# A change to a kernel

A Trainium2 kernel in raw Bass. Each change is traced through the code before it is run; then its result is given, and at the end why.

## The inputs

From the reference program:

~~~python
D_MODEL = 1024
BATCH = 1
SEQ = 512
DEPTH = 1
D_MIX = D_MODEL
HEAD_DIM = 64
GDN_HEADS = (D_MIX // 2) // HEAD_DIM
GDN_WIDTH = GDN_HEADS * HEAD_DIM
CONV_K = 4
CHUNK = 64
SWA_Q_HEADS = (D_MIX // 2) // HEAD_DIM
SWA_KV_HEADS = 2
SWA_GROUP = SWA_Q_HEADS // SWA_KV_HEADS
SWA_Q_WIDTH = SWA_Q_HEADS * HEAD_DIM
SWA_KV_WIDTH = SWA_KV_HEADS * HEAD_DIM
WINDOW = 128
BLOCK = 128
ROPE_THETA = 10000.0
N_GROUPS = 4
EXPERTS_PER_GROUP = 8
N_EXPERTS = N_GROUPS * EXPERTS_PER_GROUP
TOP_K = 2
D_EXPERT = D_MODEL // 4
EPS = 1e-6
IN_WIDTHS = (GDN_WIDTH, GDN_WIDTH, GDN_WIDTH, GDN_WIDTH, GDN_HEADS, GDN_HEADS,
             SWA_Q_WIDTH, SWA_KV_WIDTH, SWA_KV_WIDTH)
IN_WIDTH = sum(IN_WIDTHS)
MIX_OUT_WIDTH = GDN_WIDTH + SWA_Q_WIDTH
HEAD_DIM_2 = 128
HEADS_PER_GROUP = 4
DILATED_GROUPS = ((128, 1), (512, 4), (2048, 16))
N_GROUPS_2 = 3
N_ATTN_HEADS = N_GROUPS_2 * HEADS_PER_GROUP
ATTN_QKV_WIDTH = N_ATTN_HEADS * HEAD_DIM_2
BAND_BLOCK = 128
LRU_WIDTH = D_MODEL
def setup_inputs(seed=0):
    out = dict(first_inputs(seed))
    for name, value in second_inputs(seed + 1).items():
        if name != "x":
            out[name + "_2"] = value
    return out
def setup_inputs(seed=0):
    import zlib
    import numpy as np
    out = dict(_drawn_inputs(seed))
    spreads = {}
    factors = {'q_norm': 5.17,
     'k_norm': 5.405,
     'sinks': 63.76,
     'b_group': 22.529,
     'b_router': 7.832,
     'lru_b_x_2': 8.0,
     'lru_b_a_2': 8.0,
     'ffn2_norm_post_2': 3.785}
    for name, (base, spread) in spreads.items():
        noise = np.random.default_rng([zlib.crc32(name.encode()), seed]).standard_normal(out[name].shape)
        drawn = base * np.exp(spread * noise) if base else spread * noise
        out[name] = __import__('jax').numpy.asarray(drawn.astype(out[name].dtype))
    for name, factor in factors.items():
        out[name] = (out[name] * factor).astype(out[name].dtype)
    return out
~~~

## The kernel

This version passes the check below. Parts that the changes do not touch are left out, as marked.

~~~python
from contextlib import ExitStack
import numpy as np
import concourse.bass as bass
from concourse import mybir
F32 = mybir.dt.float32
F32R = mybir.dt.float32r
I32 = mybir.dt.int32
U32 = mybir.dt.uint32
BF16 = mybir.dt.bfloat16
ALU = mybir.AluOpType
ACT = mybir.ActivationFunctionType
AX_X = mybir.AxisListType.X
P = 128
T = 512
D = 1024
NT = T // P
KD = D // P
HD = 64
H = 8
NPAIR = H // 2
# ... lines 21 to 24 left out
CAP = P
# ... lines 26 to 39 left out
def constants():
# ... lines 41 to 43 left out
    parts = {
# ... lines 45 to 54 left out
    for b in (1, 2, 4, 8, 16, 32):
        parts[f"level{b}"] = ((c // b) % 2 == 1) & ((p // b) == (c // b) - 1)
    k = np.arange(2 * P)[None, :]
    rel = p + P - k
    parts["window"] = np.where((rel >= 0) & (rel < P), 0.0, -BIG)
    parts["iota"] = np.broadcast_to(c, (P, P))
    parts["before"] = (p < c)
    half = HD // 2
    parts["inv_freq"] = np.broadcast_to(
        np.power(np.float32(10000.0), -np.arange(half, dtype=np.float32) / np.float32(half)), (P, half))
    parts["tie4"] = np.broadcast_to(N_GRP - np.arange(N_GRP), (P, N_GRP))
    parts["tie8"] = np.broadcast_to(EPG - np.arange(EPG), (P, EPG))
    parts["partition"] = p
    for g, dil in enumerate(DILATIONS):
# ... lines 69 to 74 left out
        parts[f"bucket{g}"] = onehot
    q = T // DILATIONS[2]
    parts["phase16"] = np.where((p // q) == (c // q), 0.0, -BIG)
    at, where = 0, {}
    for name, a in parts.items():
# ... lines 80 to 82 left out
    return np.ascontiguousarray(np.concatenate([np.asarray(a, np.float32) for a in parts.values()], 1)), where
NAMES = [
    "x", "c", "positions", "w_ada", "b_ada", "norm_mix", "w_in", "conv_w", "a_log", "dt_bias", "gdn_out_norm",
# ... lines 86 to 92 left out
def build(nc, a, const_dram, out):
    ctx = ExitStack()
    with ctx:
        memory = ctx.enter_context(ExitStack())
        def sb(name, shape, dt=F32):
            tensors.append((name, shape))
# ... lines 99 to 102 left out
        SUCCESSOR = {
# ... lines 104 to 116 left out
            "c_diff": ("g_U", v), "c_exp": ("g_Grow", v), "attn_ready": ("g_oroot", 2), "attn_turned": ("w_turned", 1 + NPAIR),
            "attnT_ready": ("w_kT", 1), "rec_ready": ("w_qk", 1),
            "m_sigmoids": ("g_roots", 1), "l_mixed": ("g_diff", v), "l_rec": ("g_decay", v),
# ... lines 120 to 126 stand in the diff
            "wo_high": ("h_high", 80 + KD), "wo_low": ("h_low", 16 + KD), "o_turned": ("wab_loaded", 16),
            "o_high": ("qkv_taken", 12), "o_low": ("g_scaled", 1), "p1_low_dve": ("brow_stored", 48), "out1_half": ("p1_low_dve", 52),
            "x1_new": ("rows_loaded", 128),
            "g_parts": ("brow_ps", 1), "g_normed": ("brow_ready", 1), "skv_taken": ("const_loaded", 16),
# ... lines 131 to 137 stand in the diff
        def S(name):
            if name in SUCCESSOR:
                return S(SUCCESSOR[name][0])
            if name not in sems:
                sems[name] = ctx.enter_context(nc.semaphore(name))
            return sems[name]
        tally = {}
        def nxt(e, name, by=1):
            key = (str(e.engine), name)
            tally[key] = tally.get(key, before(name)) + by
            e.wait_ge(S(name), tally[key])
# ... lines 149 to 154 left out
        ident, ones, eps = con("ident"), con("ones"), con("eps")
        one = con("one")
# ... lines 157 to 162 left out
        cact = sb("cact", [P, KD])
        rows = sb("rows", [P, 256])
# ... lines 165 to 174 left out
        for name, shape in tensors[:-1] + [("hid_high", [P, HID]), ("hid_low", [P, HID]), ("between", [P, HI_AT - 2 * HID]),
                                           ("hT_high", [P, KD * T])]:
            split[name] = typed.enter_context(nc.sbuf_tensor(name + "_split", shape, F32R))
        typed.close()
        for name, shape in tensors[:-1] + [("low_end", [P, 8192]), ("expert_out", [P, 8192]), ("small_end", [P, 2616]),
                                           ("places", [P, 4096]), ("h2_low", [P, 4096])]:
            view = ctx.enter_context(nc.sbuf_tensor(name + "_moe", shape, F32R))
            split.setdefault(name, view)
        bank = [ctx.enter_context(nc.psum_tensor(f"bank{i}", [P, 512], F32)) for i in range(8)]
        def region(at, width, pattern=None, base=None, **kw):
            r = (A if base is None else base)[:, at:at + width]
            return r.rearrange(pattern, **kw) if pattern else r
        hflat = hT[:, :, :].rearrange("p k t -> p (k t)")
        ROWS = {}
        at = 0
# ... lines 190 to 193 left out
        def row(name):
            at, n = ROWS[name]
            return rows[:, at:at + n]
        SLOTS = []
        FIRST = {}
        def plan(name, sources):
            FIRST[name] = len(SLOTS)
            SLOTS.extend(sources)
        def t_slots(w, c0, c1):
            return [w[:, n:n + 256].rearrange("(k p) n -> p k n", p=P) for n in range(c0, c1, 256)]
# ... lines 204 to 208 left out
        w_ada, w_in, w_in2 = a["w_ada"][0], a["w_in"][0], a["w_in_2"][0]
# ... lines 210 to 234 left out
        P1 = list(range(FIRST["sq"], FIRST["z"] + 2))
# ... lines 236 to 238 left out
        def load(sp, first, count):
            for i in range(first, first + count):
                if i >= RING:
                    free = i - RING + 1
                    if (i - RING) in (P1[7], P1[8]):
                        free = P1[-1] + 1
                    sp.wait_ge(S("slots_used"), free)
                src = SLOTS[i]
                n = src.shape[-1]
                view = ring[:, i % RING, 0:src.shape[1] * n].rearrange("p (k n) -> p k n", n=n)
                sp.dma_start(view, src).then_inc(loaded[i % RING], 16)
# ... lines 250 to 256 left out
        wab = region(28752, KD * 16, "p (k n) -> p k n", n=16)
# ... lines 258 to 274 left out
        def sp_ada1(sp, first, count):
            for i in range(first, first + count):
                sp.dma_start(ada_w[:, i], w_ada[:, 256 * i:256 * i + 256].rearrange("(k p) n -> p k n", p=P))\
                  .then_inc(S(f"ada_loaded{i}"), 16)
        def sp_const(sp):
            sp.dma_start(K[:, n_first:n_keep], const_dram[:, n_first:n_keep]).then_inc(S("const_loaded"), 16)
# ... lines 281 to 283 left out
        def act_small(act):
            at, _ = WHERE["bucket0"]
            act.dma_start(buckets[0:33, :], const_dram[0:33, at:at + 1536]).then_inc(S("buckets_loaded"), 16)
            act.dma_start(btab[0:32, :], a["rel_bias_table_2"]).then_inc(S("buckets_loaded"), 16)
            at = 0
# ... lines 289 to 299 stand in the diff
            pe.transpose(bank[0][:, 0:120], vec1[0:120, :], ident[0:120, 0:120]).then_inc(S("vectors_turned"), 1)
            nxt(pe, "vectors2_loaded", 16 * len(VEC2))
            pe.transpose(bank[1][:, 0:88], vec2[0:88, :], ident[0:88, 0:88]).then_inc(S("vectors_turned"), 1)
# ... lines 303 to 307 left out
        def act_c(act):
            nxt(act, "columns_ready")
            at, n = col("c", VEC1)
# ... lines 311 to 345 stand in the diff
            s0, gain = (8, "norm_mix") if m0 == 0 else (32, "norm_ffn")
            at, n = col(gain, VEC1)
            dve.scalar_tensor_tensor(mod[:, s0:s0 + 8], mod[:, s0:s0 + 8], 1.0, cols1[:, at:at + n],
                                     ALU.add, ALU.mult)
            dve.drain().then_inc(S("mod_ready"), 1)
        def pe_ada2(pe, u):
            pe_ada2_turn(pe, u - 1)
            if u % 2 == 0:
                s = FIRST["ada2"] + u
                need(pe, s)
                w = slot_view(s, 256)
                for k in range(KD):
                    mm = pe.matmul(bank[7][0:1, 0:256], cact[:, k:k + 1], w[:, k, :], start=(k == 0),
                                   stop=(k == KD - 1))
                mm.then_inc(S("ada_ps"), 1)
        def act_ada2(act, u):
            if u % 2 == 0:
                nxt(act, "ada_ps")
                act.activation(ada_row[0:1, :], bank[7][0:1, 0:256], ACT.Copy).then_inc(S("ada_taken"), 1)
        def pe_ada2_turn(pe, u):
# ... lines 366 to 369 left out
            else:
                nxt(pe, "ada_acc")
            for j in range(2):
                c = slice(P * j, P * j + P)
                left, right = (ada_row[0:1, c], one[0:1, :]) if u % 2 == 0 else (ada_sum[:, u // 2 % 2, c], one)
                mm = pe.matmul(bank[7][:, 256 + 2 * u + j:257 + 2 * u + j], left, right, start=True, stop=True)
# ... lines 376 to 379 left out
        def dve_ada2_part(dve, u):
            i = u // 2
            s = FIRST["ada2"] + 2 * i + 1
            w = slot_view(s, 256)
            acc = ada_sum[:, i % 2, :]
            if u % 2 == 0:
                dve.wait_ge(loaded[s % RING], 16 * (s // RING + 1))
                if i >= 2:
                    dve.wait_ge(S("slots_used"), FIRST["ada2"] + 2 * i - 2)
                dve.tensor_scalar(acc, w[:, 0, :], cact[:, 0:1], None, ALU.mult)
            for k in range(1, 4) if u % 2 == 0 else range(4, KD):
                dve.drain()
                mm = dve.scalar_tensor_tensor(acc, w[:, k, :], cact[:, k:k + 1], acc, ALU.mult, ALU.add)
            mm.then_inc(S("ada_acc" if u % 2 else "ada_half"), 1)
        def dve_ada2(dve):
            nxt(dve, "ada_turned")
            dve_mod(dve, 16, 48, bank[7][:, 256:288])
# ... lines 397 to 402 left out
        def act_hT(act, scale, shift):
            nxt(act, "mod_ready")
            for k in range(KD):
                nxt(act, "x_turned")
                if k % 2 == 0:
                    act.activation(hT[:, k, :], bank[k][:, :], ACT.Identity, bias=shift[:, k:k + 1],
                                   scale=scale[:, k:k + 1])
                    act.drain()
                    act.activation(h_hi[:, k, :], hT[:, k, :], ACT.Copy).then_inc(S("h_high"), 1)
# ... lines 412 to 417 stand in the diff
                dve.reciprocal(ss[:, t:t + 1], rstd[:, t:t + 1])
                dve.drain()
                dve.tensor_scalar(xn[:, t, :], X[:, t, :], ss[:, t:t + 1], None, ALU.mult).then_inc(S("xn_ready"), 1)
        def dve_hT(dve, scale, shift):
            for k in range(KD):
                nxt(dve, "h_high")
                if k % 2:
                    nxt(dve, "x_turned", 2)
                    dve.tensor_scalar(hT[:, k, :], bank[k][:, :], scale[:, k:k + 1], shift[:, k:k + 1],
                                      ALU.mult, ALU.add)
# ... lines 428 to 440 stand in the diff
                mm = pe.transpose(bank[KD - 1][:, t * P:(t + 1) * P], xn1[:, t, (KD - 1) * P:KD * P], ident)
            mm.then_inc(S("x_turned"), 1)
        def pe_hT(pe):
# ... lines 444 to 453 left out
        xn1 = region(24656, 4096, "p (t n) -> p t n", n=D)
        junk1 = region(1024, D)
        convacc = region(23616, 2048, "p (b t) -> p b t", b=4)
        CONV_BANKS = (6, 7, 0, 1)
# ... lines 458 to 465 left out
        SKV, Z = FIRST["skv"], FIRST["z"]
# ... lines 467 to 476 left out
        def act_p1(act, s):
            n = SLOTS[s].shape[-1]
            act.wait_ge(loaded[s % RING], 16 * (s // RING + 1))
            if s >= Z:
                act.wait_ge(S("slots_used"), P1[7 + s - Z] + 1)
            elif s - 1 >= 4:
                old = s - 4 if s - 5 >= SKV else s - 5
                act.wait_ge(S("slots_used"), old + 1)
            if s == SKV:
                nxt(act, "wab_loaded", 16)
                act.activation(skv_hi[:, :, 256:272], wab, ACT.Copy)
            act.activation(p1_hi(s, n), slot_view(s, n), ACT.Copy).then_inc(S("p1_high"), 1)
        def p1_low(e, s, done):
            n = SLOTS[s].shape[-1]
            e.wait_ge(S("p1_high"), s + 1 + before("p1_high"))
            w = slot_view(s, n)
            parts = 1 if done == "p1_low_dve" else 4
            k = w.shape[1] // parts
            for q in range(parts):
                c = slice(q * k, q * k + k)
                i = e.tensor_tensor(p1_lo(s, n)[:, c, :], w[:, c, :], p1_hi(s, n)[:, c, :].bitcast(F32), ALU.subtract)
            if s == SKV:
                i = e.tensor_tensor(ab_lo, wab, skv_hi[:, :, 256:272].bitcast(F32), ALU.subtract)
            i.then_inc(S(done), 1)
        def need_low(pe, s):
            nxt(pe, "p1_low_dve" if s < SKV or s >= Z else "p1_low_pool")
        def pe_gemm_n(pe, s, banks, first=False):
            for half in range(2):
                need_low(pe, s + half)
# ... lines 506 to 514 stand in the diff
                        mm = three(pe, banks[t][:, :], (h_hi[:, k, c], h_lo[:, k, c]), [x[:, i, :] for x in w],
                                   k == 0, k == KD - 1)
                mm.then_inc(S("slots_used"), 1)
        def tokens(k, t):
# ... lines 519 to 524 stand in the diff
            for t in range(NT):
                c, b = slice(t * P, (t + 1) * P), bank[2 + t]
                for k in range(KD):
# ... lines 528 to 532 left out
            for i in range(NM // 2):
                s = FIRST["qkv"] + i
# ... lines 535 to 555 left out
        def pe_z(pe):
            nxt(pe, "qkv_taken", NT)
            pe_gemm_n(pe, FIRST["z"], bank[2:6])
        def act_proj1(act):
            act.activation(g_ea, row("a_log").unsqueeze(1).broadcast_to([P, NT, H]), ACT.Exp)
            for s in range(SKV, SKV + 3):
                act_p1(act, s)
# ... lines 563 to 568 left out
            for m in range(NM):
# ... lines 570 to 572 left out
                else:
                    act.wait_ge(S("slots_used"), FIRST["qkv"] + i + 1)
# ... lines 575 to 578 left out
                if j == 0 and i < 4:
                    act_p1(act, FIRST["qkv"] + i + 2)
                if m == NM - 3:
                    act_p1(act, Z)
                if m == NM - 1:
                    act_p1(act, Z + 1)
# ... lines 585 to 605 left out
        def dve_conv1(dve, m):
            at, _ = col("conv_w", VEC1)
            acc, src = convacc[:, m % 4, :], bank[CONV_BANKS[m % 4]]
# ... lines 609 to 616 left out
        def dve_proj1(dve):
            dve.wait_ge(S("slots_used"), FIRST["sq"] + 2)
# ... lines 619 to 622 left out
            dve.wait_ge(S("slots_used"), FIRST["skv"] + 1)
# ... lines 624 to 629 left out
            for m in range(NM):
# ... lines 631 to 641 left out
                if m == 9:
                    p1_low(dve, Z, "p1_low_dve")
# ... lines 644 to 646 left out
            p1_low(dve, Z + 1, "p1_low_dve")
        def dve_z(dve):
            dve.wait_ge(S("slots_used"), FIRST["z"] + 2)
# ... lines 650 to 652 left out
        def pe_qkv(pe, g, banks):
            nxt(pe, "silu_done", 4)
            for t in range(NT):
                for m in range(4):
                    mm = pe.transpose(bank[banks[t]][:, m * P:(m + 1) * P], convT[:, 4 * g + m, t * P:(t + 1) * P],
                                      ident)
                mm.then_inc(S("qkv_turned"), 1)
        def act_qkv(act, g, banks):
            for t in range(NT):
                nxt(act, "qkv_turned")
                act.activation(qkv[:, t, 512 * g:512 * g + 512], bank[banks[t]][:, :], ACT.Copy)\
# ... lines 664 to 666 left out
        def sm(at, width, pattern=None, **kw):
# ... lines 668 to 700 left out
        def dve_swa_sums(dve):
            nxt(dve, "w_squares")
            dve.tensor_reduce(w_ss[:, :, 0:H], squares_q.rearrange("p t (h e) -> p t h e", e=HD), AX_X, ALU.add)
# ... lines 704 to 709 stand in the diff
            shape = [P, NT, HD // 2]
            dve.tensor_tensor(ang, pos_f.unsqueeze(2).broadcast_to(shape),
                              con("inv_freq").unsqueeze(1).broadcast_to(shape), ALU.mult)
# ... lines 713 to 725 left out
        def pool_p1(pool):
            for s in range(SKV, Z):
                p1_low(pool, s, "p1_low_pool")
# ... lines 729 to 744 left out
        def dve_rope(dve, t):
            half = HD // 2
            for heads, src in ((H, sq4[:, t]), (2, sk3[:, t, :].rearrange("p (h e) -> p h e", e=HD))):
# ... lines 748 to 750 left out
                x1, x2 = src[:, :, 0:half], src[:, :, half:HD]
# ... lines 752 to 783 left out
        def dve_swa_turn(dve):
            nxt(dve, "w_turned")
            for j in range(NPAIR):
                nxt(dve, "w_turned")
                dve.tensor_copy(q_T[:, j, :], bank[Q_BANKS[j]][:, :]).then_inc(S("w_qT"), 1)
# ... lines 789 to 883 left out
        def act_swa(act):
# ... lines 885 to 902 left out
            def take(n):
                act.wait_ge(S("w_values"), NPAIR * (n + 1))
                act.activation(mixed[:, n, 512:1024], bank[6][:, :], ACT.Copy).then_inc(S("w_o_taken"), 1)
# ... lines 906 to 966 left out
        def dve_gdn_gate(dve):
# ... lines 968 to 971 left out
            dve.scalar_tensor_tensor(g_g, g_s, -1.0, g_ea, ALU.mult, ALU.mult).then_inc(S("g_ready"), 1)
        def scaled(e, dst, src, by, tiles=range(NT)):
# ... lines 974 to 1011 left out
        def act_gdn_prep(act):
            act.drain()
            act.activation(squares, qkv[:, :, 0:1024], ACT.Square).then_inc(S("g_squares"), 1)
# ... lines 1015 to 1017 left out
            for c in range(2):
                for i in range(2):
                    r = slice(64 * i, 64 * i + 64)
                    src = bank[6][r, 64 + 32 * c:96 + 32 * c].rearrange("p (t j i) -> p t j i", t=NT, i=2)
                    act.activation(g_dec[r, :, c, :], src[:, :, :, i], ACT.Exp)
            act.drain().then_inc(S("g_exps"), 1)
            nxt(act, "g_ss")
            act.activation(g_r, g_ss, ACT.Sqrt, bias=eps).then_inc(S("g_roots"), 1)
        def pe_gdn_sums(pe):
# ... lines 1027 to 1030 left out
            mm.then_inc(S("g_sums"), 1)
# ... lines 1032 to 1142 left out
        def act_wo(act, i):
            act.wait_ge(loaded[wo_at(i)], 16 * ((FIRST["w_out"] + i) // RING + 1))
# ... lines 1145 to 1220 left out
        def pe_xn2(pe, t):
            for half in range(2):
# ... lines 1223 to 1226 left out
                mm.then_inc(S("x_turned"), 1)
# ... lines 1228 to 1256 left out
        def act_end_step(act, s):
# ... lines 1258 to 1263 left out
            if s == LAST + 1:
                for k in range(4):
                    nxt(act, "swa_turned")
                    act.activation(swaT_hi[:, k, :], bank[SWA_BANKS[k]][:, :], ACT.Copy).then_inc(S("swa_high"), 1)
# ... lines 1268 to 1388 left out
        def act_gdn(act, first, last):
            for s in range(first, last):
                b = b_step(s)
                if b is not None:
                    t, c = b[0], b[1] // 2
                    rc = slice(64 * c, 64 * c + 64)
                    if b[1] % 2 == 0:
                        act.wait_ge(S("g_v"), 2 * t + c + 1)
                        act.activation(vnew[rc, c, :], bank[6][rc, :], ACT.Copy).then_inc(S("g_vnew"), 1)
                    else:
                        act.wait_ge(S("g_out"), 2 * t + c + 1)
                        act.activation(mixed[rc, t, 0:512], bank[7][rc, :], ACT.Copy).then_inc(S("g_o_taken"), 1)
# ... lines 1401 to 1409 left out
                for u in units(s, L0 + 1, L0 + 4):
                    act.wait_ge(S("g_Tt"), TM_AT[u, phase(u, s) - L0] + before("g_Tt"))
                    act.activation(flat(Tm[u % 2]), bank_a(u)[:, :], ACT.Copy).then_inc(S("g_Tm"), 1)
                for u in units(s, TURN, GROW):
                    p, t = phase(u, s), u // 2
                    if p < GROW and u % 2 == 0:
# ... lines 1416 to 1418 left out
                        act.activation(flat((kT, qT)[p]), bank_a(u)[:, :], ACT.Copy).then_inc(S("g_T_even"), 1)
# ... lines 1420 to 1422 left out
                for u in units(s, L0, L0 + 4):
# ... lines 1424 to 1427 left out
                    act.activation(flat(Xs[u % 2]), bank_a(u)[:, :], ACT.Copy).then_inc(S("g_Xs"), 1)
# ... lines 1429 to 1454 left out
        def dve_gdn(dve, first, last):
            for s in range(first, last):
# ... lines 1457 to 1477 left out
                for u in units(s, TURN, X1):
# ... lines 1479 to 1491 left out
                    if p == KQ:
# ... lines 1493 to 1506 left out
                        dve.tensor_tensor(tt, four(ident), ml, ALU.subtract).then_inc(S("g_T1"), 1)
# ... lines 1508 to 1539 left out
        def dve_out1(dve, t):
            tmp = region(26728, 1024, "p (b n) -> p b n", b=2)
            for half in range(2):
# ... lines 1543 to 1545 left out
                else:
                    dve.wait_ge(S("slots_used"), FIRST["w_out"] + 4)
# ... lines 1548 to 1552 left out
        def dve_xn2(dve, t):
# ... lines 1554 to 1556 left out
            for half in range(2):
                c = slice(512 * half, 512 * half + 512)
                dve.tensor_scalar(xn2[:, t % 2, c], X[:, t, c], ss[:, t:t + 1], None, ALU.mult)\
                   .then_inc(S("xn_ready"), 1)
# ... lines 1561 to 1593 left out
        SLOTS_ = 2 * T
        xn2 = region(6144, 2048, "p (b n) -> p b n", b=2)
        h2_high = region(0, 4096, "p (t n) -> p t n", base=split["low_end"], t=NT)
        h2_low = region(0, 4096, "p (t n) -> p t n", base=split["h2_low"], t=NT)
        h2tok = region(8192, 4096, "p (t n) -> p t n", t=NT)
        iota_wide = region(12288, SLOTS_)
# ... lines 1600 to 1612 left out
        def mr(at, width, pattern=None, **kw):
# ... lines 1614 to 1641 left out
        w_row = mr(0, SLOTS_ + CAP)
# ... lines 1643 to 1652 left out
        def pe_route(pe):
# ... lines 1654 to 1687 left out
            for half in range(2):
# ... lines 1689 to 1694 left out
                mm.then_inc(S("w_row_ps"), 1)
# ... lines 1696 to 1718 left out
        def act_route(act):
# ... lines 1720 to 1728 left out
            for k in range(KD):
                nxt(act, "m_x_ps", 2 if k else 1)
                act.activation(m_xT[:, k, 0:512], bank[2 * k % 8][:, :], ACT.Copy).then_inc(S("m_x_even"), 1)
            nxt(act, "m_x_ps")
            for n in range(0, 8, 2):
                s = (2 + n) % 8
                nxt(act, "r_C_turned", 2 if n else 1)
                act.activation(m_GT[:, s, :], bank[s][:, :], ACT.Copy).then_inc(S("r_CT_even"), 1)
# ... lines 1737 to 1746 left out
        def dve_route(dve):
# ... lines 1748 to 1820 left out
            dve.tensor_tensor(r_wl, r_w, r_wh.bitcast(F32), ALU.subtract).then_inc(S("w_split"), 1)
# ... lines 1822 to 1829 left out
            i.then_inc(S("w_row"), 1)
# ... lines 1831 to 1834 left out
        def pool_route(pool):
            pool.wait_ge(S("slots_used"), FIRST["w_out"] + 4)
            for s in range(8):
                i = pool.tensor_scalar(iota_wide[:, s * P:(s + 1) * P], con("iota"), float(P * s), None, ALU.add)
            i.then_inc(S("iota_wide"), 1)
            for t in (1, 2, 3, 0):
                nxt(pool, "h2_ready")
                i = pool.tensor_tensor(h2_low[:, t, :], h2tok[:, t, :], h2_high[:, t, :].bitcast(F32), ALU.subtract)
                i.then_inc(S("h2_low"), 1)
# ... lines 1844 to 1964 left out
        ITEMS = (2 * T - 1) // CAP
# ... lines 1966 to 1997 left out
        def more(e, body):
            e.wait_ge(S("r_count"), 1)
            count = e.value_load(o_count[0:1, 0:1], min_val=0, max_val=ITEMS)
# ... lines 2001 to 2005 left out
        def sp_more(sp):
            nxt(sp, "h2_ready", NT)
            def body(n):
# ... lines 2009 to 2012 left out
                sp.wait_ge(S("w_row_ps"), 2 + before("w_row_ps"))
                sp.dma_start(o_dn, flat_rows(w_down, ex, D)).then_inc(S("o_loaded"), 16)
            more(sp, body)
        def pe_more(pe):
            def body(n):
# ... lines 2018 to 2023 left out
                pe.transpose(bank[1][:, 0:P], ident, ident).then_inc(S("o_free"), 1)
# ... lines 2025 to 2044 left out
        def pe_moe_end(pe):
# ... lines 2046 to 2053 left out
            def add(dst, half, s, t):
                left = m_GT[:, s, t * P:(t + 1) * P]
# ... lines 2056 to 2130 left out
        def sp_ffn(sp, tag):
            f = FIRST[tag]
            wg, wu = a[f"{tag}_w_gate_2"][0], a[f"{tag}_w_up_2"][0]
            def load_slot(n, it, src):
                sp.dma_start(raw(n).rearrange("p (k n) -> p k n", n=src.shape[-1]),
                             src.rearrange("(k p) n -> p k n", p=P)).then_inc(S(f"{tag}_raw{n % 3}"), 16)
# ... lines 2137 to 2153 left out
        def act_high(act, tag, n, it=0):
            act.wait_ge(S(f"{tag}_raw{n % 3}"), 32 * it + (16 * (n // 3 + 1) + before(f"{tag}_raw{n % 3}")))
            act.activation(high(n), raw(n), ACT.Copy).then_inc(S(f"{tag}_high"), 1)
# ... lines 2157 to 2161 left out
        def pool_ffn(pool, tag):
            def one(n, it=0):
# ... lines 2164 to 2181 left out
        def pe_ffn(pe, tag):
            f = FIRST[tag]
            def parts(n, cols):
# ... lines 2185 to 2238 left out
        def pe_xT(pe, t, at=ALL_BANKS):
            for half in range(2):
# ... lines 2241 to 2243 left out
                mm.then_inc(S("x_turned"), 1)
# ... lines 2245 to 2288 left out
        def act_rows_in(act, post_name, pre_name, after=None):
# ... lines 2290 to 2294 left out
        def turned_of(t, half, at=(0, 2, 4, 6)):
# ... lines 2296 to 2298 left out
        def act_squares(act, t, last):
            for half in range(2):
                if t < NT - 1 or half == 0:
                    nxt(act, "tile_done")
                else:
                    act.wait_ge(S("slots_used"), last)
# ... lines 2305 to 2316 left out
        def act_xT(act, t, at=ALL_BANKS):
            for half in range(2):
                nxt(act, "x_turned")
                act.activation(split_at(hT_hi, t, half), turned_of(t, half, at), ACT.Copy).then_inc(S("xT_high"), 1)
# ... lines 2321 to 2356 left out
        def dve_unit(dve, t):
# ... lines 2358 to 2360 left out
            for half in range(2):
                c = slice(512 * half, 512 * half + 512)
                dve.scalar_tensor_tensor(f_xn[t % 2][:, 4 * half:4 * half + 4, :],
                                         X[:, t, c].rearrange("p (k n) -> p k n", k=4), ss[:, t:t + 1],
                                         pre[:, c].rearrange("p (k n) -> p k n", k=4), ALU.mult, ALU.mult)\
                   .then_inc(S("xn_ready"), 1)
        def dve_xT(dve, t, at=ALL_BANKS):
# ... lines 2368 to 2403 left out
        brow_dram = [nc.dram_tensor(f"bias_rows{g}", (4, BIAS[g][1]), F32, kind="Internal").ap() for g in range(3)]
        rec_dram = nc.dram_tensor("attention_rows", (2, T, REC), F32, kind="Internal").ap()
        buckets = region(2048, 1536)
        btab = region(3584, 12)
        brow = region(4096, 1536, "p (g j) -> p g j", g=3)
        turned = [region(12288, 1024, "p (h k) -> p h k", h=4), region(13312, 512, "p (h k) -> p h k", h=4),
# ... lines 2410 to 2416 stand in the diff
            dve.drain().then_inc(S("brow_ready"), 1)
        def pe_bias(pe):
            nxt(pe, "buckets_loaded", 32)
            nxt(pe, "btab_ones")
            for g in range(3):
                mm = pe.matmul(bank[2 + g][0:12, :], btab[0:33, :], buckets[0:33, 512 * g:512 * g + 512],
                               start=True, stop=True)
            mm.then_inc(S("brow_ps"), 1)
        def act_bias_store(act):
            nxt(act, "brow_ready")
            for g, (w, n) in enumerate(BIAS):
                act.dma_start(brow_dram[g], brow[4 * g:4 * g + 4, g, 0:n]).then_inc(S("brow_stored"), 16)
        def act_tables(act):
            for g, (w, n) in enumerate(BIAS):
                src = bass.AP(brow_dram[g].tensor, 0, [[1, P], [n, 4], [1, w]])
                act.dma_start(turned[g], src).then_inc(S("tables_loaded"), 16)
            at, n = WHERE["phase16"]
            act.dma_start(phase16, const_dram[:, at:at + n]).then_inc(S("tables_loaded"), 16)
        def dve_tables(dve):
            nxt(dve, "tables_loaded", 64)
# ... lines 2437 to 2440 left out
        MIX = FIRST["q0"]
        N_MIX = FIRST["ffn2"] - MIX
        XR, GL0, LRU, ATTN, GL1, YR, REC_W, OUT2 = (FIRST[n] - MIX for n in ("xr", "gl0", "lru", "attn", "gl1", "yr", "rec", "w_out2"))
        SPLIT = [n for n in range(N_MIX) if not LRU <= n < GL1]
        QKV_SLOTS = XR
        def sp_mix(sp):
            for n in range(N_MIX):
                sp.wait_ge(S("slots_used"), MIX + n - 2)
                src = SLOTS[MIX + n]
                cols = src.shape[-1]
                sp.dma_start(raw(n)[:, 0:src.shape[1] * cols].rearrange("p (k n) -> p k n", n=cols), src)\
# ... lines 2452 to 2468 left out
        def pe_split_t(pe, dst, w, j, hi, lo, ready=None):
            for k in range(KD):
                if ready == "hT_low":
                    rest_low(pe, k)
                elif ready is not None:
# ... lines 2474 to 2492 left out
        DUNITS = [(0, n, hs, max(n - 1, 0), P if n == 0 else 2 * P) for n in range(NT) for hs in ((0, 1), (2, 3))]
# ... lines 2494 to 2501 left out
        def record(u):
            g, i, hs, k0, w = DUNITS[u]
            return comb[0][:, i, :] if g == 0 else rec[:, i, :]
        def pe_scores(pe, u):
            g, i, hs, k0, w = DUNITS[u]
# ... lines 2507 to 2512 left out
        def pe_p_turn(pe, u):
            g, i, hs, k0, w = DUNITS[u]
# ... lines 2515 to 2518 left out
        def pe_values(pe, u):
            g, i, hs, k0, w = DUNITS[u]
# ... lines 2521 to 2572 left out
        def exps(act, u):
            g, i, hs, k0, w = DUNITS[u]
# ... lines 2575 to 2580 left out
        def turned_copy(act, u):
            g, i, hs, k0, w = DUNITS[u]
# ... lines 2583 to 2595 left out
        def act_mix(act):
            mix_high(act, 1)
            act_coefficients(act)
            for n in range(GL0):
                mix_high(act, n + 2)
                for j in range(2):
# ... lines 2602 to 2610 left out
                    else:
# ... lines 2612 to 2615 left out
                        act.activation(l_in[:, j, 3:3 + T], bank[j][:, :], ACT.Copy).then_inc(S(f"d_taken{j}"), 1)
# ... lines 2617 to 2632 left out
            for n in range(YR, REC_W):
                mix_high(act, n + 2)
                for j in range(2):
# ... lines 2636 to 2640 left out
                    act.activation(rec_hi[:, m, :], l_r(m), ACT.Copy).then_inc(S("rec_high"), 1)
# ... lines 2642 to 2657 left out
        def dve_scores(dve, u):
            g, i, hs, k0, w = DUNITS[u]
# ... lines 2660 to 2675 left out
        def dve_outputs(dve, u):
            g, i, hs, k0, w = DUNITS[u]
# ... lines 2678 to 2740 left out
        def pool_mix(pool):
            for n in range(N_MIX):
                if n in SPLIT and n < N_MIX - 1:
                    mix_low(pool, n)
                for step in (2 * n - 4, 2 * n - 3):
# ... lines 2746 to 2748 left out
                    g, i, hs, k0, w = DUNITS[u]
# ... lines 2750 to 2825 left out
        merged_hi.append(region(10240, T, base=split["hid_high"]))
# ... lines 2827 to 2984 left out
        def sp_out(sp):
            nxt(sp, "x_new", 3 * NT)
            for t in range(NT):
                nxt(sp, "x_new")
                sp.dma_start(out[t * P:(t + 1) * P, :], X[:, t, :]).then_inc(S("out_stored"), 16)
            sp.wait_ge(S("out_stored"), 16 * NT + before("out_stored"))
        block = ctx.enter_context(nc.Block())
        def c1(i):
            return mod[:, i:i + 8]
        @block.sync
# ... lines 2995 to 3004 stand in the diff
            sp_moe(sp)
            sp.wait_ge(S("gu_used"), N_EXP)
            sp.wait_ge(S("dn_used"), N_EXP)
            sp_ffn(sp, "ffn1")
            sp_mix(sp)
            sp_ffn(sp, "ffn2")
            sp_out(sp)
        @block.scalar
# ... lines 3013 to 3029 stand in the diff
            act_swa_turn(act)
            act_swa(act)
# ... lines 3032 to 3034 left out
            act_norm2(act, c1(32), c1(24))
# ... lines 3036 to 3043 left out
            act_rows_in(act, "ffn1_norm_post_2", "mix_norm_pre_2", FIRST["ffn1"] + 2 * NPAIRS)
            act_between(act, FIRST["ffn1_down"] + NPAIRS, "mix")
# ... lines 3046 to 3048 left out
            act_between(act, FIRST["w_out2"] + 4, "ffn2")
            act_ffn(act, "ffn2")
            act_rows_in(act, "ffn2_norm_post_2", None, FIRST["ffn2"] + 2 * NPAIRS)
            act_last(act, FIRST["ffn2_down"] + NPAIRS)
        @block.tensor
# ... lines 3054 to 3064 stand in the diff
            pe_qkv(pe, 2, V_BANKS)
            pe_swa_turn(pe)
# ... lines 3067 to 3081 left out
            for t in (2, 3):
                pe_xT(pe, t)
            all_low(pe)
# ... lines 3085 to 3099 stand in the diff
            dve_gdn_prep(dve)
            dve_z(dve)
            dve_swa_turn(dve)
            dve_swa(dve)
            dve_gdn(dve, 3, N_STEP)
            dve_norm2(dve, c1(32), c1(24))
# ... lines 3106 to 3143 left out
~~~

## The check

Each version is built for the chip and then run in the instruction-level simulator with its race detector on. The run must end, and the outputs must be finite and agree with the reference within bounds. A version can fail by a data race, a semaphore race, a deadlock, NaN or inf, wrong values, a read of memory that it has not written, or a refusal by the build. The simulator fills memory that was never written with NaN and refuses most reads of bytes that still belong to an earlier tile. The race detector takes semaphore waits and drains, with what follows from them, as order. Queue order serves between TensorE's matmuls and transposes, except in the row-tile case below; on another engine it does not order a compute instruction's write after an earlier compute instruction's read, whatever the distance. It also counts as data races, when nothing orders them, two engines on one PSUM bank and 32-partition quadrant, reads included; two matmuls from different row tiles of one tiling mode into one bank and quadrant; and two Pool instructions in which different Q7 cores both read or both write the same 16 partitions, the cores being counted from each operand's start partition. A wait on an engine's compute instruction covers its earlier compute instructions. Most reads of SBUF or PSUM bytes last written under another tensor's name are refused, padding included.

## Change 1, to the kernel above

~~~diff
--- before.py
+++ after.py
@@ -120,7 +120,7 @@
             "rec_high": ("w_squares", 1),
             "rest_low": ("btab_ones", 1),
             "rest_raw1": ("sq_taken", 1), "rest_raw2": ("proj1_done", 1), "m_merged": ("g_G", 1), "ada_taken": ("conv_in", 12), "ada_acc": ("vectors_turned", 2),
-            "h2_low": ("g_squares", 1), "w_split": ("g_ready", 1), "w_row_ps": ("g_sums", 1), "w_row": ("w_qT", NPAIR), "iota_wide": ("ada_sums", 5),
+            "h2_low": ("g_squares", 1), "w_split": ("g_ready", 1), "w_row_ps": ("g_sums", 1), "w_row": ("w_qT", NPAIR), "iota_wide": ("ada_sums", 4),
             "p1_high": ("x_loaded", 64), "tile_done": ("p1_high", 75), "m_high": ("r_wexp", 1), "m_low": ("r_taken", 1), "xT_high": ("g_MT", 8), "hT_low": ("g_X1", 8),
             "p1_low_pool": ("buckets_loaded", 32), "swa_turned": ("p1_low_pool", 39), "swa_high": ("qkvT_ps", 6), "swa_low": ("positions_loaded", 16),
             "h_high": ("vectors_loaded", 80), "h_low": ("ident_loaded", 16),
@@ -131,7 +131,7 @@
             "g_beta": ("vectors2_loaded", 128), "g_Tt": ("silu_done", 12), "g_Tm": ("qkv_turned", 12), "ada_turned": ("conv_done", 12), "ffn2_high": ("ffn1_high", 33), "ffn2_low": ("ffn1_low", 33),
             "ffn1_raw0": ("ada_loaded0", 16), "ffn1_raw1": ("ada_loaded1", 16), "ffn1_raw2": ("ada_loaded2", 16),
             "ffn2_raw0": ("ada_loaded3", 16), "ffn2_raw1": ("ada_loaded4", 16), "ffn2_raw2": ("ada_loaded5", 16),
-            "out_stored": ("ada_loaded6", 16), "tables_loaded": ("ada_loaded7", 16), "g_exps": ("ada1_ps", 1),
+            "out_stored": ("ada_loaded6", 16), "tables_loaded": ("ada_loaded7", 16), "g_exps": ("ada1_ps", 6), "ada_half": ("ada1_taken", 5),
         }
         def before(name):
             return SUCCESSOR[name][1] if name in SUCCESSOR else 0
@@ -289,11 +289,11 @@
             for name, n in VEC2:
                 act.dma_start(vec2[at:at + n, :], chunked(a[name], n)).then_inc(S("vectors2_loaded"), 16)
                 at += n
-        def act_rows(act):
+        def sp_rows(sp):
             for name, (at, n) in ROWS.items():
                 src = a[name][0:1, :].broadcast_to([P, n])
-                act.dma_start(rows[:, at:at + n], src).then_inc(S("rows_loaded"), 16)
-            act.dma_start(wab, w_in[:, 2048:2064].rearrange("(k p) n -> p k n", p=P)).then_inc(S("wab_loaded"), 16)
+                sp.dma_start(rows[:, at:at + n], src).then_inc(S("rows_loaded"), 16)
+            sp.dma_start(wab, w_in[:, 2048:2064].rearrange("(k p) n -> p k n", p=P)).then_inc(S("wab_loaded"), 16)
         def pe_small(pe):
             nxt(pe, "ident_loaded", 16)
             nxt(pe, "vectors_loaded", 16 * len(VEC1))
@@ -311,35 +311,56 @@
             act.activation(cact[:, :], cols1[:, at:at + n], ACT.Silu).then_inc(S("cact_ready"), 1)
         ada_w = region(6144, 16384, "p (i k n) -> p i k n", i=8, n=256)
         ada_acc = region(22528, 2048, "p (i n) -> p i n", i=8)
-        ADA_PE = (0, 3, 5)
-        def pe_ada1(pe, first, count):
-            for i in range(first, first + count):
-                if i in ADA_PE:
-                    if i == 0:
-                        nxt(pe, "cact_ready")
-                    pe.wait_ge(S(f"ada_loaded{i}"), 16)
-                    for j in range(2):
-                        for k in range(KD):
-                            mm = pe.matmul(bank[7][:, 2 * i + j:2 * i + j + 1], ada_w[:, i, k, j * P:(j + 1) * P],
-                                           cact[:, k:k + 1], start=(k == 0), stop=(k == KD - 1))
-                else:
-                    nxt(pe, "ada_sums")
-                    for j in range(2):
-                        mm = pe.matmul(bank[7][:, 2 * i + j:2 * i + j + 1], ada_acc[:, i, j * P:(j + 1) * P],
-                                       one, start=True, stop=True)
-            if first + count == 8:
-                mm.then_inc(S("ada1_ps"), 1)
-        def dve_ada1(dve, slots):
-            for i in slots:
-                if i == 1:
-                    nxt(dve, "cact_ready")
-                dve.wait_ge(S(f"ada_loaded{i}"), 16)
-                dve.tensor_scalar(ada_acc[:, i], ada_w[:, i, 0], cact[:, 0:1], None, ALU.mult)
-                for k in range(1, KD):
-                    dve.drain()
-                    mm = dve.scalar_tensor_tensor(ada_acc[:, i], ada_w[:, i, k], cact[:, k:k + 1], ada_acc[:, i],
-                                                  ALU.mult, ALU.add)
-                mm.then_inc(S("ada_sums"), 1)
+        ada1_row = region(29680, 256)
+        def pe_ada1_row(pe, i):
+            if i == 0:
+                nxt(pe, "cact_ready")
+            pe.wait_ge(S(f"ada_loaded{i}"), 16)
+            last = KD if i < 7 else KD // 2
+            for k in range(last):
+                mm = pe.matmul(bank[7][0:1, 0:256], cact[:, k:k + 1], ada_w[:, i, k, :], start=(k == 0),
+                               stop=(k == last - 1))
+            mm.then_inc(S("ada1_ps"), 1)
+        def act_ada1(act):
+            nxt(act, "ada1_ps")
+            act.activation(ada1_row[0:1, :], bank[7][0:1, 0:256], ACT.Copy).then_inc(S("ada1_taken"), 1)
+        def pe_ada1_cols(pe, i):
+            parts = []
+            if i % 2 == 0 or i == 7:
+                nxt(pe, "ada1_taken")
+                parts.append((ada1_row[0:1, :], one[0:1, :]))
+            if i % 2:
+                nxt(pe, "ada_sums")
+                parts.append((ada_acc[:, i, :], one))
+            for j in range(2):
+                for n, (left, right) in enumerate(parts):
+                    mm = pe.matmul(bank[7][:, 256 + 2 * i + j:257 + 2 * i + j], left[:, j * P:(j + 1) * P], right,
+                                   start=(n == 0), stop=(n == len(parts) - 1))
+            return mm
+        def pe_ada1(pe):
+            for t, (row_block, sums) in enumerate(((0, ()), (2, (1,)), (4, (3,)))):
+                pe_ada1_row(pe, row_block)
+                pe_turn1(pe, t)
+                pe_ada1_cols(pe, row_block)
+                for i in sums:
+                    pe_ada1_cols(pe, i)
+            pe_turn1(pe, NT - 1)
+            pe_ada1_cols(pe, 5)
+            pe_ada1_row(pe, 6)
+            pe_ada1_cols(pe, 6)
+            pe_ada1_row(pe, 7)
+            pe_ada1_cols(pe, 7).then_inc(S("ada1_ps"), 1)
+        def dve_ada1(dve, i):
+            k0 = 0 if i < 7 else KD // 2
+            if i == 1:
+                nxt(dve, "cact_ready")
+            dve.wait_ge(S(f"ada_loaded{i}"), 16)
+            dve.tensor_scalar(ada_acc[:, i], ada_w[:, i, k0], cact[:, k0:k0 + 1], None, ALU.mult)
+            for k in range(k0 + 1, KD):
+                dve.drain()
+                mm = dve.scalar_tensor_tensor(ada_acc[:, i], ada_w[:, i, k], cact[:, k:k + 1], ada_acc[:, i],
+                                              ALU.mult, ALU.add)
+            mm.then_inc(S("ada_sums"), 1)
         def dve_mod(dve, m0, m1, sums):
             dve.tensor_tensor(mod[:, m0:m1], sums, cols1[:, m0:m1], ALU.add)
             dve.drain()
@@ -412,6 +433,8 @@
                 else:
                     act.activation(h_hi[:, k, :], bank[k][:, :], ACT.Identity, bias=shift[:, k:k + 1],
                                    scale=scale[:, k:k + 1]).then_inc(S("h_high"), 1)
+                if k == 3:
+                    act_p1(act, 1)
         def dve_xn(dve, xn):
             for t in range(NT):
                 nxt(dve, "rms_ready")
@@ -428,13 +451,14 @@
                     dve.drain()
                 dve.tensor_tensor(h_lo[:, k, :], hT[:, k, :], h_hi[:, k, :].bitcast(F32), ALU.subtract)\
                    .then_inc(S("h_low"), 1)
-        def pe_turn1(pe):
-            for t in range(NT):
-                nxt(pe, "xn_ready")
-                for k in range(KD - 1):
-                    mm = pe.transpose(bank[k][:, t * P:(t + 1) * P], xn1[:, t, k * P:(k + 1) * P], ident)
-                    if t == NT - 1:
-                        mm.then_inc(S("x_turned"), 1)
+                if k == 5:
+                    p1_low(dve, 1, "p1_low_dve")
+        def pe_turn1(pe, t):
+            nxt(pe, "xn_ready")
+            for k in range(KD - 1):
+                mm = pe.transpose(bank[k][:, t * P:(t + 1) * P], xn1[:, t, k * P:(k + 1) * P], ident)
+                if t == NT - 1:
+                    mm.then_inc(S("x_turned"), 1)
         def pe_turn1_last(pe):
             nxt(pe, "mod_ready")
             for t in range(NT):
@@ -506,9 +530,7 @@
                 w = (p1_hi(s + half, 512), p1_lo(s + half, 512))
                 for i in range(4):
                     k = 4 * half + i
-                    if first and k == 0:
-                        nxt(pe, "h_low", 4)
-                    elif first and k >= 4:
+                    if first:
                         nxt(pe, "h_low")
                     for t in range(NT):
                         c = slice(t * P, (t + 1) * P)
@@ -519,6 +541,7 @@
             return hT[:, k, t * P:(t + 1) * P]
         def pe_proj1(pe):
             pe_gemm_n(pe, FIRST["sq"], bank[0:4], True)
+            nxt(pe, "const_loaded", 16)
             nxt(pe, "sq_taken")
             need_low(pe, SKV)
             lo = p1_lo(SKV, 256)
@@ -704,6 +727,7 @@
             dve.tensor_reduce(w_ss[:, :, H:NW], squares_k.rearrange("p t (h e) -> p t h e", e=HD), AX_X, ALU.add)\
                .then_inc(S("w_ss"), 1)
         def dve_angles(dve):
+            nxt(dve, "const_loaded", 16)
             nxt(dve, "positions_loaded", 16)
             dve.tensor_copy(pos_f, pos_i)
             dve.drain()
@@ -2410,7 +2434,6 @@
                   region(13824, 512, "p (h k) -> p h k", h=4)]
         phase16 = Pd[:, 0, 0:P]
         def dve_bias(dve):
-            dve.memset(btab[32:33, :], 1.0).then_inc(S("btab_ones"), 1)
             nxt(dve, "brow_ps")
             for g in range(3):
                 dve.tensor_copy(brow[0:12, g, :], bank[2 + g][0:12, :])
@@ -2995,10 +3018,14 @@
         def _(sp):
             sp_small(sp)
             sp_x(sp)
-            sp_ada1(sp, 0, 8)
+            sp_ada1(sp, 0, 6)
+            load(sp, 0, 1)
+            sp_ada1(sp, 6, 2)
+            load(sp, 1, 1)
             sp_const(sp)
+            sp_rows(sp)
             sp_positions(sp)
-            load(sp, 0, FIRST["ada2"])
+            load(sp, 2, FIRST["ada2"] - 2)
             load(sp, FIRST["ada2"], MOE_AT - FIRST["ada2"])
             sp_moe_first(sp)
             sp_more(sp)
@@ -3013,17 +3040,17 @@
         def _(act):
             act_small(act)
             act_c(act)
-            act_rows(act)
-            act_bias_store(act)
             nxt(act, "x_loaded", 16 * NT)
             act_norm(act, junk1)
+            act_bias_store(act)
+            for i in range(3):
+                act_ada1(act)
             nxt(act, "brow_stored", 48)
+            act_p1(act, 0)
+            for i in range(2):
+                act_ada1(act)
+            act_hT(act, c1(8), c1(0))
             nxt(act, "rows_loaded", 16 * len(ROWS))
-            act.wait_ge(S("x_turned"), 1)
-            act.wait_ge(S("ada_sums"), 2)
-            for s in (0, 1):
-                act_p1(act, s)
-            act_hT(act, c1(8), c1(0))
             act_proj1(act)
             act_gdn_prep(act)
             act_qkv(act, 2, V_BANKS)
@@ -3054,11 +3081,8 @@
         def _(pe):
             pe_small(pe)
             pe_bias(pe)
-            pe_ada1(pe, 0, 1)
-            pe_turn1(pe)
-            pe_ada1(pe, 1, 7)
+            pe_ada1(pe)
             pe_turn1_last(pe)
-            nxt(pe, "const_loaded", 16)
             pe_proj1(pe)
             pe_z(pe)
             nxt(pe, "g_exps")
@@ -3085,15 +3109,17 @@
             pe_ffn(pe, "ffn2")
         @block.vector
         def _(dve):
+            dve.memset(btab[32:33, :], 1.0).then_inc(S("btab_ones"), 1)
             dve_small(dve)
-            dve_bias(dve)
             nxt(dve, "x_loaded", 16 * NT)
             dve_xn(dve, xn1)
-            dve_ada1(dve, (1, 2, 4, 6, 7))
-            for s in (0, 1):
-                p1_low(dve, s, "p1_low_dve")
-            nxt(dve, "ada1_ps")
-            dve_mod(dve, 0, 16, bank[7][:, 0:16])
+            dve_bias(dve)
+            for i in (1, 3, 5):
+                dve_ada1(dve, i)
+            p1_low(dve, 0, "p1_low_dve")
+            dve_ada1(dve, 7)
+            nxt(dve, "ada1_ps", 6)
+            dve_mod(dve, 0, 16, bank[7][:, 256:272])
             dve_hT(dve, c1(8), c1(0))
             nxt(dve, "rows_loaded", 16 * len(ROWS))
             dve_proj1(dve)
~~~

### Trace

1. The hunks, in order.
   - SUCCESSOR: `iota_wide` now starts at `ada_sums` 4, `g_exps` at `ada1_ps` 6, and `ada_half` shares `ada1_taken` from 5.
   - `act_rows` becomes `sp_rows`: the same DMAs into `rows` and `wab`, on SP.
   - `pe_ada1`/`dve_ada1` are rewritten. Even blocks and half of block 7 go through a row in `bank[7][0:1, 0:256]`, then `ada1_row` = region(29680, 256), then columns 256+2i+j. PE interleaves `pe_turn1(pe, t)`.
   - `act_hT` gains `act_p1(act, 1)` after k=3; `dve_hT` gains `p1_low(dve, 1, ...)` after k=5.
   - `pe_turn1` takes one t.
   - `pe_gemm_n`, first: one `h_low` wait per k, where k=0 waited for 4.
   - The `const_loaded` wait moves into `pe_proj1` and `dve_angles`.
   - The `btab` memset leaves `dve_bias` and goes first on the Vector queue.
   - Queue orders: SP interleaves loads, ACT moves `act_bias_store` after `act_norm` and drops the `x_turned`/`ada_sums` waits, DVE moves `dve_bias` after `dve_xn`.

2. Semaphore constants. `ada_sums` is raised for i = 1, 3, 5, 7, which gives 4. `ada1_ps` is raised by rows 0, 2, 4, 6, 7 and once by cols 7, which gives 6. `act_ada1` runs 3 + 2 = 5 times. All agree with SUCCESSOR. `nxt(dve, "ada1_ps", 6)` waits for the last one, and PE's `nxt(pe, "g_exps")` waits for 7.

3. Bank 7 handover. Does PE touch bank 7 while ACT reads the row? After `pe_ada1_row(pe, 0)` come transposes into banks 0 to 6. Next, `pe_ada1_cols(pe, 0)` waits `ada1_taken` 1 before it writes bank 7. Row 2 follows those cols, and row 4 follows cols 2 and 1. Cols 5 comes after taken 3, row 6 raises 4, cols 6 waits taken 4, row 7 raises 5, and cols 7 waits taken 5 and `ada_sums` 4. No overlap.

   A row's `start` clears written-bits but, by the Trainium skill's PSUM page, not data, so columns already finished at 256 and up survive. Block 7 accumulates its two parts back to back with no other start between them. `dve_mod` reads 256:272 after `ada1_ps` 6. This closes.

4. `ada1_row` is written by ACT and read by PE as K=1 operands, one partition each side. Its next write follows the next `ada1_ps`, which PE raises after the earlier cols matmuls. Whether 29680..29936 is shared with another region rests on lines left out.

5. Liveness of the start. DVE: memset, `dve_small`, `dve_xn` (needs `rms_ready` from `act_norm`), `dve_bias` (needs `brow_ps`). ACT: `act_norm`, then `act_bias_store` (needs `brow_ready`), then three `act_ada1`. PE: `pe_bias` (needs the memset and the bucket loads), row 0, `pe_turn1(0)` (needs `xn_ready`), cols 0 (needs ACT). ACT's third take needs row 4, which lies behind cols 1 and `ada_sums` 1, which DVE gives after `dve_bias`. No cycle.

6. Does `dve_bias` still read its banks in time? `pe_bias` writes `bank[2 + g][0:12, :]` for g = 0, 1, 2, that is banks 2, 3 and 4. `dve_bias` reads `bank[2 + g][0:12, :]` into `brow`.
   - Before the change, DVE ran `dve_bias` ahead of `dve_xn`, and `dve_bias` ends in `dve.drain().then_inc(S("brow_ready"), 1)`. PE's `nxt(pe, "xn_ready")` in `pe_turn1` therefore followed the copies.
   - After the change, DVE runs `dve_xn(dve, xn1)` for all four tiles first, and `dve_bias` after.
   - PE's order is `pe_bias`, `pe_ada1_row(pe, 0)` (waits `cact_ready`, `ada_loaded0`), then `pe_turn1(pe, 0)`. Its only wait is `xn_ready`, met by DVE's t=0 `tensor_scalar`, while t = 1, 2, 3 still stand before `dve_bias` on that queue.

7. What `pe_turn1(pe, 0)` writes: for k in 0..6, `bank[k][:, 0:128]`. With k = 2, 3, 4 that is all 128 partitions of the banks holding the bias rows, so columns 0:128 of partitions 0:12 are overwritten.

   Is there a later wait that saves it? `pe_ada1_cols(pe, 0)` waits `ada1_taken` 1, and ACT gives that only after `act_bias_store` saw `brow_ready`. That orders the copies before t=1's transposes, but it stands after the t=0 transposes on PE. The wait is one tile too late. Nothing else printed on PE between `pe_bias` and `pe_turn1(pe, 0)` depends on `dve_bias`. DVE's wait on `brow_ps` orders its copy after `pe_bias`, not against the transposes. PE's write and DVE's read of banks 2 to 4, quadrant 0, are unordered: a data race, and a bank conflict if they meet in time. If the transposes land first, the bias rows are also wrong.

8. The relaxed `h_low` wait. `pe_gemm_n(pe, FIRST["sq"], bank[0:4], True)` writes `banks[t]`, banks 0 to 3, already at k=0. Those banks still hold transposed x for `act_hT`/`dve_hT`, one bank per k. The old `nxt(pe, "h_low", 4)` meant k = 0..3 had been taken.

   Now PE starts on `h_low` 17 (base 16), raised by DVE after k=0. DVE next runs k=1: `dve.tensor_scalar(hT[:, k, :], bank[k][:, :], ...)`, which reads bank 1. Does `need_low` hold PE back? For s=0 it waits only for `p1_low(dve, 0, ...)`, which DVE issues before `dve_hT`. It does not.

   So PE's k=0, t=1 matmul into bank 1 and DVE's k=1 read of bank 1 are unordered, and likewise bank 3 at k=3. ACT's reads of banks 1 to 3 are not covered by `h_low` 17 either. This is a second race of the same kind.

9. Remaining places.
   - `act_p1(0)` follows `ada1_ps` 3, which covers PE's reads of `ada_w` blocks 0, 2 and 4 and, through cols 1, DVE's of block 1. The removed waits had covered blocks 0, 1 and 2. Where `p1_hi` and `p1_lo` lie is left out.
   - `act_p1(1)` at k=3 precedes DVE's k=5 wait on `p1_high` without a cycle.
   - `rows` and `wab` keep their waits `rows_loaded` and `wab_loaded`.
   - `const_loaded` is waited for on PE before SKV and on DVE in `dve_angles`.

10. Weighing. Counts and liveness hold, so a hang is unlikely. Two places lost their order over PSUM banks: first, transposes of tile 0 into banks 2 to 4 against `dve_bias`, then matmuls into banks 1 and 3 against `dve_hT`. Both follow from printed lines and hold on every schedule as missing order. Wrong values would follow too, but the race detector meets the first pair earlier. The forecast is a data race.

Verdict before the run: it fails with a data race (chance of passing: 3 in 100).

### Result

The version failed with a data race.

~~~text
PsumBankConflict: PSUM bank conflict (core 0): DVE READ(bank2) and the earlier PE WRITE(bank2) both use PSUM bank 2, partitions 0-31, and nothing orders them: the earlier instruction is PE instruction #16 and engine DVE is only synchronized with PE instructions through #5.
Prior Instruction I-2396 :  PE Matmult out=[dt.float32@bank2_set:[[512, 128], [1, 128]]] in=[dt.float32@constants_set:[[2096, 128], [1, 128]], dt.float32@arena_set+24912:[[30096, 128], [1, 128]]] start_tensor_calc=True stop_tensor_calc=True is_transpose=True tile_size=(128, 128) tile_position=(0, 0) 
Current Instruction I-11101 : DVE TensorCopy wait:S[brow_ps]>=1 out=[dt.float32@arena_set+4096:[[30096, 12], [1, 512]]] in=[dt.float32@bank2_set:[[512, 12], [1, 512]]] 
~~~

## Trying a fix

Steps 6 and 7 found it: PE #16, I-2396, reads arena 24912 = 24656 + 2 * 128, tile 0 and k=2 of `xn1`; I-11101 is `dve_bias` with g=0, synchronized through #5. The patch also mends step 8's `h_low` race.

~~~diff
--- before.py
+++ after.py
@@ -531,7 +531,9 @@
                 for i in range(4):
                     k = 4 * half + i
-                    if first:
+                    if first and k >= NT:
                         nxt(pe, "h_low")
                     for t in range(NT):
+                        if first and k == 0:
+                            nxt(pe, "h_low")
                         c = slice(t * P, (t + 1) * P)
                         mm = three(pe, banks[t][:, :], (h_hi[:, k, c], h_lo[:, k, c]), [x[:, i, :] for x in w],
@@ -3112,7 +3114,7 @@
             dve.memset(btab[32:33, :], 1.0).then_inc(S("btab_ones"), 1)
             dve_small(dve)
+            dve_bias(dve)
             nxt(dve, "x_loaded", 16 * NT)
             dve_xn(dve, xn1)
-            dve_bias(dve)
             for i in (1, 3, 5):
                 dve_ada1(dve, i)
~~~

With `dve_bias` first, the `xn_ready` wait before tile 0's transposes covers the bias copies; `brow_ps` needs nothing from `dve_xn`, so no cycle arises. At k=0 each bank t now waits for `h_low` t + 1, which covers both its readers. The waits still total eight. The main risk is a hidden overlap of `p1_hi`, `p1_lo` or `ada1_row` with another region, whose placement rests partly on left-out lines. Chance of passing: 77 in 100.

The patched version passed the check.

The pass confirms the patch as a whole: it cures the bank 2 fault and leaves the bank reads of `dve_hT` ordered. The `h_low` hunk was not tested alone, so step 8's race rests on the code. The patched version was not run on a chip. It gives up the change's order of `dve_xn` before `dve_bias`, and it puts one wait per bank at k=0 in place of the change's one wait per k below 4. The try's "both its readers" fits banks 1 and 3 only; ACT alone reads banks 0 and 2 there. No further place shows in the printed lines.

## Why change 1 failed

A wait on an engine's compute instruction covers its earlier compute instructions and none that stand behind it, by the check's rules. Before the change `dve_bias` stood ahead of `dve_xn`, so `xn_ready` also covered the bias copies.

A chip can be harmed: columns 0 to 127 of the bias rows can be overwritten before the copy, and where the two accesses meet in time the Trainium skill's PSUM page gives an error and mostly wrong data for the reader.

The trace in hindsight. The forecast of a data race was right, and steps 6 and 7 decided it. Step 8's second fault was not shown by a run of its own. The patched version does not have it: `h_low` is waited for before each of the four t at k = 0, so bank t is written only after `h_low` 17 + t.

Step 5's "No cycle" holds for the part it follows. Step 10 expected the detector to meet the first pair earlier, and it did. Its "Wrong values would follow too" goes too far: that depends on the timing, as step 7 says, and the run ended at the race. Steps 4 and 9 leave the places of `ada1_row`, `p1_hi` and `p1_lo` to left-out lines; the patched version passes with the same places, which settles that doubt for the check.

To carry over. When a block that uses a buffer, such as a PSUM bank, is moved later on its engine, check whether a semaphore raised by a block it now follows was what let another engine reuse that buffer.
